# A change to a kernel

A Trainium2 kernel in raw Bass. Each change is traced through the code before it is run; then its result is given, and at the end why.

## The inputs

From the reference program:

~~~python
D_MODEL = 1024
BATCH = 1
SEQ = 256
DEPTH = 2
DEC_BATCH = 1
DEC_SEQ = 1024
PAST_LEN = 256
GRID_W = 64
EPS = 1e-6
ADA_CHUNKS = 6
DN_HEADS = 4
DN_DK = 128
DN_DV = 128
DN_CONV = 3
DN_CHUNK = 64
QK_WIDTH = DN_HEADS * DN_DK
V_WIDTH = DN_HEADS * DN_DV
POOL_WINDOWS = (2, 4, 8, 16)
POOL_GROUPS = 4
POOL_WIDTH = D_MODEL // 2
POOL_GW = POOL_WIDTH // POOL_GROUPS
OFF_Z = 2 * QK_WIDTH + V_WIDTH
OFF_AB = OFF_Z + V_WIDTH
OFF_POOL = OFF_AB + 4 * DN_HEADS
MIX0_IN = OFF_POOL + POOL_WIDTH
HY_WIDTH = D_MODEL
HY_ORDER = 2
HY_SHORT = 3
HY_EMB = 33
HY_BANDS = (HY_EMB - 1) // 2
HY_FFN = 64
HY_MAX_DECAY = math.log(1e-2) / 0.3
HY_MIN_DECAY = math.log(1e-2) / 1.5
FFN_HIDDEN = 2816
FFN_CONV = 3
kernel_name = 'hybrid_deltanet_pool_hyena_diffusion_step'
~~~

The reference program's inputs, by name, type and shape:

~~~text
x_prompt: float32 [1, 256, 1024]
x_sample: float32 [1, 1024, 1024]
state_l0_fwd: float32 [1, 4, 128, 128]
state_l0_bwd: float32 [1, 4, 128, 128]
c: float32 [1, 1024]
c_ctx: float32 [1024]
l0_ada_w: float32 [1024, 6144]
l0_ada_b: float32 [6144]
l0_norm1: float32 [1024]
l0_w_in: float32 [1024, 2576]
l0_dn_conv_w: float32 [3, 1536]
l0_dn_a_log: float32 [2, 4]
l0_dn_dt_bias: float32 [2, 4]
l0_dn_norm_w: float32 [128]
l0_pool_w: float32 [4, 128, 128]
l0_pool_scale: float32 [512]
l0_w_out: float32 [1024, 1024]
l0_norm2: float32 [1024]
l0_ffn_up: float32 [1024, 5632]
l0_ffn_conv_w: float32 [3, 3, 2816]
l0_ffn_conv_b: float32 [2816]
l0_ffn_down: float32 [2816, 1024]
l1_ada_w: float32 [1024, 6144]
l1_ada_b: float32 [6144]
l1_norm1: float32 [1024]
l1_w_in: float32 [1024, 3072]
l1_hy_short_w: float32 [3, 3072]
l1_hy_short_b: float32 [3072]
l1_hy_w1: float32 [33, 64]
l1_hy_b1: float32 [64]
l1_hy_w2: float32 [64, 64]
l1_hy_b2: float32 [64]
l1_hy_w3: float32 [64, 64]
l1_hy_b3: float32 [64]
l1_hy_w4: float32 [64, 4096]
l1_hy_freq: float32 [64]
l1_hy_bias: float32 [2, 1024]
l1_w_out: float32 [1024, 1024]
l1_norm2: float32 [1024]
l1_ffn_up: float32 [1024, 5632]
l1_ffn_conv_w: float32 [3, 3, 2816]
l1_ffn_conv_b: float32 [2816]
l1_ffn_down: float32 [2816, 1024]
final_norm: float32 [1024]
~~~

## The kernel

This version passes the check below. Parts that the changes do not touch are left out, as marked.

~~~python
import math
from contextlib import ExitStack
import concourse.bass as bass
import numpy as np
from concourse import mybir
F32 = mybir.dt.float32
F32R = mybir.dt.float32r
ALU = mybir.AluOpType
ACT = mybir.ActivationFunctionType
AX = mybir.AxisListType
P = 128
D = 1024
KD = D // P
NS, NP_ = 1024, 256
N = NS + NP_
NT = N // P
# ... lines 17 to 19 left out
HEADS = 4
# ... lines 21 to 30 left out
EMB = 33
HC = 256
NCH = D // HC
LEVELS = 7
# ... lines 35 to 67 left out
    for name, L in (("s", NS), ("p", NP_)):
# ... lines 69 to 115 left out
    def __init__(self, sem, names, rounds=1, before=0):
        self.sem, self.names, self.rounds, self.before = sem, list(names), rounds, before
        self.index = {s: i for i, s in enumerate(self.names)}
        assert len(self.index) == len(self.names)
        self.made = 0
    def at(self, step, round_=0):
        return self.before + round_ * len(self.names) + self.index[step] + 1
    def end(self):
        return self.before + self.rounds * len(self.names)
    def did(self, step, round_=0):
        self.made += 1
        assert self.before + self.made == self.at(step, round_), (self.names, step, round_, self.made)
        return self.sem, 1
def build(nc, A, OUT):
    with ExitStack() as ctx:
# ... lines 131 to 133 left out
        PS = ctx.enter_context(nc.psum_tensor("PS", [P, 8, 512], F32))
# ... lines 135 to 170 left out
        def bcast(ap, n):
            return ap.unsqueeze(2).to_broadcast([ap.shape[0], ap.shape[1], n])
        def over(ap, n):
            return ap.unsqueeze(1).to_broadcast([P, n, ap.shape[1]])
        used = {}
        def steps(name, names, rounds=1):
            handle, before = used.get(name) or (sem(name), 0)
            s = Steps(handle, names, rounds, before)
            used[name] = handle, s.end()
            return s
# ... lines 181 to 185 left out
            def at(self, k):
                return self.sem, self.before + 16 * k
# ... lines 188 to 254 left out
        def load_x(r, slots, pairs):
# ... lines 256 to 261 left out
            def bank(t):
                return pairs[t % len(pairs)]
# ... lines 264 to 269 left out
            def turn(eng, t):
                eng.wait_ge(s_x[t % slots], 16 * (t // slots + 1))
                for half, who in ((0, ve), (1, ac)):
                    if t >= len(pairs):
                        eng.wait_ge(who.sem, who.at(("lo", "hi")[half], t - len(pairs)))
                    for k in range(4):
                        kk = 4 * half + k
                        m = eng.transpose(PS[:, bank(t) + half, k * P:(k + 1) * P], XR[t % slots][:, kk * P:(kk + 1) * P], ident)
                    m.then_inc(*pe.did(("lo", "hi")[half], t))
            def low_channels(eng, t):
                eng.wait_ge(pe.sem, pe.at("lo", t))
                eng.tensor_copy(XT[:, 0:4, t * P:(t + 1) * P], PS[:, bank(t), :].rearrange("p (k t) -> p k t", t=P)).then_inc(*ve.did("lo", t))
                eng.wait_ge(ac.sem, ac.at("square", t))
                eng.tensor_reduce(SS[:, t:t + 1], SQX[t % 2], AX.X, ALU.add).then_inc(*ve.did("sum", t))
            def high_channels(eng, t):
# ... lines 285 to 289 left out
                eng.activation(XT[:, 4:8, t * P:(t + 1) * P], PS[:, bank(t) + 1, :].rearrange("p (k t) -> p k t", t=P), ACT.Copy).then_inc(*ac.did("hi", t))
# ... lines 291 to 316 left out
        def _(pe):
# ... lines 318 to 332 left out
            for t in range(NT):
                x_turn(pe, t)
                if t in ADA_BEHIND:
                    n = ADA_BEHIND.index(t)
# ... lines 337 to 341 left out
        def _(ve):
# ... lines 343 to 347 left out
            for t in range(NT):
                x_low(ve, t)
                if t in ADA_BEHIND:
                    rows(ADA_BEHIND.index(t))
            ve.wait_ge(peT0.sem, peT0.end())
            ve.wait_ge(ac0.sem, ac0.at("cols1"))
            ve.tensor_tensor(MOD[:, 0, 0:16], PS[:, 4, 0:32].rearrange("p (m j) -> p m j", j=2), bcast(vec("l0_ada_b", 0, 16), 2), ALU.add)\
# ... lines 355 to 358 left out
            ve.tensor_tensor(SCALE_A[:, 0], SCALE_A[:, 0], bcast(vec("l0_norm1", 0, 8), 2), ALU.mult).then_inc(*veM.did("scale"))
            ve.tensor_copy(SCALE_A[:, 4], bcast(vec("final_norm", 0, 8), 2)).then_inc(*veM.did("last"))
# ... lines 361 to 363 left out
        def norm(prev, x_ready, squares, which, shift, early, order=range(KD)):
# ... lines 365 to 385 left out
            def _(eng):
# ... lines 387 to 392 left out
                for b, (a, n) in enumerate(CHUNKS):
                    m = eng.matmul(PS[:, 3 + b, 0:n], ones, DIAG[:, a // P:(a + n) // P, :].rearrange("p t c -> p (t c)"), start=True, stop=True)
                m.then_inc(*pe.did("spread"))
            def slot(k):
                return SQ[1 + k % 2 if k else 0]
            @program("ac")
            def _(eng):
                for k, f in enumerate(order):
# ... lines 401 to 403 left out
                    eng.activation(slot(k), XT[:, f, :], ACT.Square).then_inc(*ac.did("sq", k))
# ... lines 405 to 417 left out
            def _(eng):
# ... lines 419 to 421 left out
                eng.tensor_tensor(DIAG, over(ident, NT), bcast(SS, P), ALU.mult).then_inc(*ve.did("diag"))
# ... lines 423 to 436 left out
            def _(eng):
                for k in range(1, KD):
# ... lines 439 to 441 left out
                    eng.tensor_tensor(SQ[0], SQ[0], slot(k), ALU.add).then_inc(*poS.did(f"add{k}"))
# ... lines 443 to 447 left out
        def first_norm(prev, shift, early):
# ... lines 449 to 465 left out
            def _(eng):
                eng.wait_ge(ve.sem, ve.at("diag"))
                for b, (a, n) in enumerate(CHUNKS):
# ... lines 469 to 484 left out
            def _(eng):
# ... lines 486 to 489 left out
                eng.tensor_tensor(DIAG, over(ident, NT), bcast(SS, P), ALU.mult).then_inc(*ve.did("diag"))
# ... lines 491 to 511 left out
        def weight_ring(region, count, raws=2, slots=None):
            RAW, HI, LO = slots or ([region.take(1024) for _ in range(raws)], [region.half(1024) for _ in range(2)], [region.half(1024) for _ in range(2)])
            class Ring:
# ... lines 515 to 523 left out
                def view(self, slot, shape):
                    return slot[:, 0:shape[0] * shape[1]].rearrange("p (a b) -> p a b", b=shape[1])
# ... lines 526 to 543 left out
        def product(eng, bank, weights, halves_of, first, last):
            wh, wl = weights
            xh, xl = halves_of
            for n_, (w, x) in enumerate(((wh, xh), (wh, xl), (wl, xh))):
                for b, (a, n) in enumerate(CHUNKS):
                    m = eng.matmul(PS[:, bank + b, 0:n], w, x[:, a:a + n], start=first and n_ == 0, stop=last and n_ == 2)
# ... lines 550 to 552 left out
        def mixer_even(before_norm, prev, h_ready, early):
            x_r = Region(XT_AT, HT_AT)
            PO, KT = x_r.take(HEADS, N), x_r.take(HEADS, N)
# ... lines 556 to 564 left out
            ABS, GG, BT, TA = r.take(NT, 16), r.take(NT, 8), r.take(NT, 8), r.take(NT, 8)
            DTB, ALOG = r.take(8), r.take(8)
            SQM, LVM = r.take(6, P), late.take(2, LEVELS, P)
# ... lines 568 to 571 left out
            WU = GAP + NS + GAP + NP_ + GAP
# ... lines 573 to 584 left out
            dest = {"q": QT, "k": KT, "v": VT}
# ... lines 586 to 595 left out
            def fetch_half(eng, h):
                if h >= 2:
                    eng.wait_ge(peB.sem, peB.at("rows", h - 2))
                layer, m = divmod(NA + h // 2, 12)
# ... lines 600 to 620 left out
            def modulation(eng):
# ... lines 622 to 630 left out
                for i in range(1, 2):
                    layer, second = divmod(i, 2)
# ... lines 633 to 635 left out
                for i in range(1, 2):
                    layer, second = divmod(i, 2)
                    eng.tensor_tensor(SCALE_A[:, i], SCALE_A[:, i], bcast(vec(f"l{layer}_norm{second + 1}", 0, 8), 2), ALU.mult).then_inc(*veB.did(f"scale{i}"))
            norm_tiles = [(KT, g, 1.0) for g in range(4)] + [(QT, g, float(P) ** -0.5) for g in range(4)]
# ... lines 640 to 661 left out
            for g, w in enumerate(WINDOWS):
# ... lines 663 to 667 left out
            def _(eng):
                for i, (kind, g, at) in enumerate(tiles):
# ... lines 670 to 674 left out
                    if i == 1:
# ... lines 676 to 681 left out
                        eng.dma_start(SQM, A["k_squares"][:, 2 * P:8 * P].rearrange("p (a b) -> p a b", b=P)).then_inc(s_small, 16)
# ... lines 683 to 706 left out
            def gates(eng):
                eng.wait_ge(veG.sem, veG.at("abs"))
                eng.activation(TA, TA, ACT.Exp, scale=-1.0).then_inc(*acG.did("exp_a"))
                eng.wait_ge(acG.sem, acG.at("exp_a"))
                eng.activation(TA, TA, ACT.Ln, bias=1.0).then_inc(*acG.did("ln"))
                eng.activation(pair(BT), a_cols[:, :, :, 1, :], ACT.Exp, scale=-1.0).then_inc(*acG.did("sig"))
                eng.wait_ge(s_small, 64)
                eng.activation(ALOG, ALOG, ACT.Exp).then_inc(*acG.did("a"))
            @program("pe")
            def _(eng):
                for i in range(n_t):
# ... lines 718 to 722 left out
                    for k in range(KD):
# ... lines 724 to 734 left out
                        if 0 <= n < N_L2 and k == KD - 1:
                            eng.wait_ge(acR.sem, acR.at("s", n))
                            eng.matmul(PSF[:, SUM:SUM + NP_], ones, SQ[:, NS:N], start=True, stop=True).then_inc(*peN.did("p", n))
# ... lines 738 to 768 left out
            def _(eng):
                ended(eng, *prev)
                eng.wait_ge(veZ.sem, veZ.end())
                for i, (kind, g, _) in enumerate(tiles):
# ... lines 773 to 776 left out
                    if 0 <= i - 7 < N_L2:
# ... lines 778 to 781 left out
                        eng.activation(RB[:, 0:NS], PSF[:, SUM:SUM + NS], ACT.Sqrt, bias=eps).then_inc(*acR.did("s", i - 7))
                        eng.wait_ge(peN.sem, peN.at("p", i - 7))
                        eng.activation(RB[:, NS:N], PSF[:, SUM:SUM + NP_], ACT.Sqrt, bias=eps).then_inc(*acR.did("p", i - 7))
# ... lines 785 to 801 left out
                    for a, n, j in GROUPS:
# ... lines 803 to 806 left out
                        elif kind == "ab":
                            m = eng.activation(PAD[0:16, a:a + n], PSF[0:16, 1536 * (i % 2) + a:1536 * (i % 2) + a + n], ACT.Copy)
                        elif kind == "z":
# ... lines 810 to 829 left out
            def _(eng):
# ... lines 831 to 833 left out
                for g, w in enumerate(WINDOWS):
                    eng.wait_ge(ac.sem, ac.at("p", g))
                    src = UPAD
                    for i in range(doubled[g]):
                        if i:
                            eng.wait_ge(ve.sem, ve.at(f"pool{g}.d{i - 1}"))
                        elif g:
# ... lines 841 to 882 left out
            def _(eng):
# ... lines 884 to 887 left out
                eng.tensor_tensor(pair(GG), a_cols[:, :, :, 0, :], pair(over(DTB, NT)), ALU.add).then_inc(*veG.did("dt"))
                eng.wait_ge(veG.sem, veG.at("dt"))
                eng.scalar_tensor_tensor(TA, GG, -1.0, GG, ALU.mult, ALU.max).then_inc(*veG.did("abs"))
                eng.wait_ge(acG.sem, acG.at("a"))
                eng.scalar_tensor_tensor(GG, GG, 0.0, TA, ALU.max, ALU.add).then_inc(*veG.did("g"))
                eng.wait_ge(veG.sem, veG.at("g"))
                eng.scalar_tensor_tensor(GG, GG, -1.0, over(ALOG, NT), ALU.mult, ALU.mult).then_inc(*veG.did("ga"))
# ... lines 895 to 907 left out
            B = [{nm: buf(nm) for nm in ("S", "L", "M0", "M1", "X", "Y", "R", "QK", "QD", "KD", "VB", "VN")} for _ in range(2)]
            C = [{nm: late.take(4) for nm in ("gc", "gl", "eg", "egl", "cd", "nb")} for _ in range(2)]
            IT = NT
            LV = range(1, LEVELS)
            RAW0, HI0, LO0 = late.take(1024), late.half(1024), late.half(1024)
            w = Region(late_at, late_at + 4096)
            RAW1, HI1, LO1, SS = w.take(1024), w.half(1024), w.half(1024), w.take(HEADS * NT)
            OUT_ORDER = list(range(HEADS, KD)) + list(range(HEADS))
            ring_out = weight_ring(None, KD, 2, ([RAW0, RAW1], [HI0, HI1], [LO0, LO1]))
            w_out = A["l0_w_out"].rearrange("(k p) n -> p k n", p=P)
            def load_out(eng, i):
                m = OUT_ORDER[i]
# ... lines 920 to 935 stand in the diff
                first, count = (0, NS // P) if it < NS // P else (NS // P, NP_ // P)
                return it if d == 0 else first + count - 1 - (it - first)
            def cols(it, d):
                c = chunk(it, d)
                return slice(c * P, (c + 1) * P)
            def bank(d, b):
                return PS[:, 4 * d + b, :].rearrange("p (h t) -> p h t", t=P)
            LAST = (P - 1, 0)
            @program("sp")
            def _(eng):
                ended(eng, *part1)
                eng.dma_start(LVM.rearrange("p a b c -> p (a b c)"), A["k_level"]).then_inc(s_mask, 16)
                for d, name in enumerate(("state_l0_fwd", "state_l0_bwd")):
                    eng.dma_start(B[d]["S"], A[name][0].rearrange("h k v -> k h v")).then_inc(s_state, 16)
                for i in range(2):
                    eng.wait_ge(s_z[i], 32)
                load_out(eng, 0)
                for d in range(2):
                    eng.wait_ge(pe_d[d].sem, pe_d[d].at("vt", NS // P - 1))
                eng.dma_start(VT[:, :, 0:NS], z_dram[:, :, 0:NS].rearrange("h p n -> p h n")).then_inc(s_zb, 16)
                for d, name in enumerate(("new_f", "new_b")):
# ... lines 957 to 970 stand in the diff
                eng.wait_ge(s_small, 64)
                def heads(d, b, f):
                    for hd in range(HEADS):
                        m = f(bank(d, b)[:, hd, :], hd)
                    return m
                for stage, d, it in SCHEDULE:
# ... lines 977 to 988 stand in the diff
                        heads(d, 3, lambda o, hd: eng.transpose(o, KT[:, hd, cs], ident)).then_inc(*pe.did("kt", it))
                        eng.wait_ge(ve.sem, ve.at("gl", it))
                        eng.wait_ge(ac.sem, ac.at("eq", it))
                        heads(d, 0, lambda o, hd: eng.transpose(o, VT[:, hd, cs], ident)).then_inc(*pe.did("vt", it))
                    elif stage == "inverse":
                        eng.wait_ge(ve.sem, ve.at("x", it))
                        heads(d, 3, lambda o, hd: eng.transpose(o, bf["X"][:, hd, :], ident)).then_inc(*pe.did("xt", it))
                    elif v and stage[0] == "r":
                        if v == 1:
                            eng.wait_ge(ac.sem, ac.at("y", it))
                        else:
                            eng.wait_ge(ve.sem, ve.at(f"y{v - 1}", it))
                        eng.wait_ge(po.sem, po.at(f"lm{v}", it))
                        lm = bf[f"M{v % 2}"]
                        heads(d, 0, lambda o, hd: eng.matmul(o, lm[:, hd, :], bf["Y"][:, hd, :], start=True, stop=True)).then_inc(*pe.did(f"r{v}", it))
                        if v > 1:
                            heads(d, 1, lambda o, hd: eng.transpose(o, bf["Y"][:, hd, :], ident)).then_inc(*pe.did(f"t{v}", it))
# ... lines 1006 to 1027 stand in the diff
                ended(eng, *part1, *part2)
                eng.wait_ge(s_small, 64)
                for stage, d, it in SCHEDULE:
                    pe, ve, ac, po, bf, cc, c = pe_d[d], ve_d[d], ac_d[d], po_d[d], B[d], C[d], chunk(it, d)
                    v = int(stage[1:]) if stage[1:].isdigit() else 0
# ... lines 1033 to 1040 stand in the diff
                        tt("ta", bf["L"], bank(d, 0), bcast(cc["gc"], P), ALU.subtract)
                        eng.wait_ge(ve.sem, ve.at("ta", it))
                        tt("tb", bf["QK"], bf["L"], over(SQM[:, 3 + 2 * d, :], HEADS), ALU.add)
                        tt("tc", bf["L"], bf["L"], over(SQM[:, 2 + 2 * d, :], HEADS), ALU.add)
                        tt("gl", cc["gl"], bank(d, 0)[:, :, LAST[d]], cc["gc"], ALU.subtract)
                    elif stage == "scores":
                        eng.wait_ge(ac.sem, ac.at("ea", it))
                        eng.wait_ge(pe.sem, pe.at("qk", it))
                        tt("l", bf["L"], bf["L"], bank(d, 1), ALU.mult)
                        tt("qk", bf["QK"], bf["QK"], bank(d, 2), ALU.mult)
                    elif stage == "mask":
                        beta = BT[:, c, 4 * d:4 * d + 4]
                        eng.wait_ge(ac.sem, ac.at("egl", it))
                        eng.scalar_tensor_tensor(cc["nb"], cc["eg"], -1.0, beta, ALU.mult, ALU.mult).then_inc(*ve.did("nb", it))
                        eng.wait_ge(pe.sem, pe.at("kt", it))
# ... lines 1056 to 1063 stand in the diff
                            eng.wait_ge(ve.sem, ve.at("x", it))
                            eng.wait_ge(ac.sem, ac.at("y", it))
# ... lines 1066 to 1078 stand in the diff
                        twin = [j for j in range(IT) if chunk(j, 1 - d) == c][0]
                        if twin < it:
                            eng.wait_ge(ve_d[1 - d].sem, ve_d[1 - d].at("o", twin))
                            tt("o", o, o, bank(d, 1), ALU.add)
                        else:
# ... lines 1084 to 1096 stand in the diff
                ended(eng, *part1, *part2)
                for stage, d, it in SCHEDULE:
                    pe, ve, ac, bf, cc = pe_d[d], ve_d[d], ac_d[d], B[d], C[d]
                    v = int(stage[1:]) if stage[1:].isdigit() else 0
                    if (d, it) == (0, 0) and stage in POOL_AT_STAGE:
# ... lines 1102 to 1113 stand in the diff
                        eng.wait_ge(pe.sem, pe.at("xt", it))
                        eng.activation(bf["Y"], bank(d, 3), ACT.Copy).then_inc(*ac.did("y", it))
                    elif v and stage[0] == "r":
                        eng.wait_ge(pe.sem, pe.at(f"r{v}", it))
                        eng.activation(bf["R"], bank(d, 0), ACT.Copy).then_inc(*ac.did(f"r{v}", it))
                        if v > 1:
                            eng.wait_ge(pe.sem, pe.at(f"t{v}", it))
                            eng.activation(bf["X"], bank(d, 1), ACT.Copy).then_inc(*ac.did(f"x{v}", it))
                    elif stage == "new":
                        eng.wait_ge(pe.sem, pe.at("vn", it))
                        eng.activation(bf["VN"], bank(d, 0), ACT.Copy).then_inc(*ac.did("vn", it))
            @program("po")
            def _(eng):
                ended(eng, *part1, *part2)
                eng.wait_ge(s_mask, 16)
                for stage, d, it in SCHEDULE:
                    pe, ve, ac, po, bf, c = pe_d[d], ve_d[d], ac_d[d], po_d[d], B[d], chunk(it, d)
                    v = int(stage[1:]) if stage[1:].isdigit() else 0
                    if (d, it) == (0, 0) and stage in POOL_AT_STAGE:
                        pool_lo(eng, POOL_AT_STAGE.index(stage))
                    if (stage, d, it) == ("start", 0, NS // P):
                        ring_out.lo(eng, 0)
                    if stage == "scores":
                        eng.wait_ge(ve.sem, ve.at("l", it))
# ... lines 1138 to 1153 stand in the diff
            PIECES = [(i, b) for i in range(HEADS) for b in range(len(CHUNKS))]
            peH = steps("pe_head", ["t"], HEADS)
            peHb = steps("pe_head_over", ["b"], len(PIECES))
            acH = steps("ac_head", ["sq"], HEADS)
            acHr = steps("ac_head_root", ["root"])
            acHi = steps("ac_headhi", ["hi"], HEADS)
            veH = steps("ve_head", [f"gate{i}" for i in range(HEADS)] + ["inv", "diag0", "diag1"] + [f"mul0{b}" for b in range(3)]
                        + ["diag2"] + [f"mul1{b}" for b in range(3)] + ["diag3"] + [f"mul{i}{b}" for i in (2, 3) for b in range(3)])
# ... lines 1162 to 1164 left out
            def _(eng):
                ended(eng, *part3)
                eng.dma_start(ZT[:, :, NS:N], z_dram[:, :, NS:N].rearrange("h p n -> p h n")).then_inc(s_zb, 16)
# ... lines 1168 to 1174 left out
            def _(eng):
                ended(eng, *part3)
# ... lines 1177 to 1223 left out
            def _(eng):
                ended(eng, *part3)
# ... lines 1226 to 1239 left out
            def _(eng):
                ended(eng, *part3)
# ... lines 1242 to 1248 left out
                def diagonal(i):
                    if i >= 2:
                        eng.wait_ge(peHb.sem, peHb.at("b", 3 * (i - 2) + 2))
                    eng.tensor_tensor(DIAG[i % 2], over(ident, NT), bcast(SS[:, NT * i:NT * (i + 1)], P), ALU.mult).then_inc(*veH.did(f"diag{i}"))
                def scale(i):
                    for b, (at, n) in enumerate(CHUNKS):
                        q = PIECES.index((i, b))
# ... lines 1256 to 1266 left out
                for i, m in enumerate(OUT_ORDER):
# ... lines 1268 to 1275 left out
            def _(eng):
                ended(eng, *part3)
# ... lines 1278 to 1284 left out
            def x_ready(eng, k):
                eng.wait_ge(veP.sem, veP.at("p", OUT_ORDER.index(k)))
# ... lines 1287 to 1331 left out
        def conv_glu(layer, before_norm, prev, h_ready, early):
# ... lines 1333 to 1339 left out
            for j in range(KH):
                items += [("a", j, 0), ("g", j, 0)]
                for g, tiles in enumerate(GROUPS_OF):
                    if j == min(tiles[-1] + (1 if len(tiles) == 3 else 2), KH - 1):
                        items += [("d", g, m) for m in range(4)]
            at = {it: i for i, it in enumerate(items)}
# ... lines 1346 to 1361 left out
            veD = steps("ve_resffn", ["s0", "p0", "s1", "p1"], 4 * len(GROUPS_OF))
# ... lines 1363 to 1372 left out
            def _(eng):
                ended(eng, *before_norm)
                for i, (kind, j, m) in enumerate(items):
# ... lines 1376 to 1393 left out
            def _(eng):
                for i, (kind, j, mp) in enumerate(items):
# ... lines 1396 to 1405 left out
                    if kind in "ag":
                        for k in range(KD):
# ... lines 1408 to 1413 left out
                            if k == 1 and NQ:
                                eng.wait_ge(s_aw[2], 16 * (q + 2))
                                for kk in range(KD):
                                    lane = kk % LANES
                                    m = eng.matmul(PS[32 * lane:32 * lane + 32, 6 + q % 2, 0:P], CW[:, kk, :], QW[:, kk, :], start=kk < LANES, stop=kk >= KD - LANES)
# ... lines 1419 to 1429 left out
                    for half in range(2):
# ... lines 1431 to 1434 left out
                        for n, tl in enumerate(tiles):
                            (hh, _), (hl, _) = HIDS[tl % SLOTS]
                            cs = slice(half * P, (half + 1) * P)
                            m = product(eng, 3 * half, (w[0][:, n, cs], w[1][:, n, cs]), (hh, hl), n == 0, n == len(tiles) - 1)
# ... lines 1439 to 1442 left out
            def _(eng):
                ended(eng, *prev)
                eng.wait_ge(veZ.sem, veZ.end())
                for i, (kind, j, m) in enumerate(items):
# ... lines 1447 to 1452 left out
                    if kind == "a":
# ... lines 1454 to 1457 left out
                        eng.activation(inner, psum(0, NS).rearrange("p (r c) -> p r c", c=GRID_W), ACT.Copy).then_inc(*ac.did("grid", j))
                        eng.activation(PAD[:, GRID + 1:GRID + 1 + NP_], PSF[:, NS:N], ACT.Copy).then_inc(*ac.did("line", j))
# ... lines 1460 to 1462 left out
                    elif kind == "g":
# ... lines 1464 to 1469 left out
            def _(eng):
                ended(eng, *prev)
                for i, (kind, j, m) in enumerate(items):
# ... lines 1473 to 1478 left out
            def _(eng):
                ended(eng, *prev)
                eng.memset(PAD, 0.0).then_inc(*veZ.did("pad"))
                for i, (kind, j, mp) in enumerate(items):
                    if kind == "d" and j == len(GROUPS_OF) - 1 and mp == 0 and NQ:
                        eng.wait_ge(peQt.sem, peQt.end())
                        for odd in range(2):
# ... lines 1486 to 1488 left out
                            eng.tensor_tensor(out, two, bcast(bias, 2), ALU.add).then_inc(*veQ.did(f"mod{odd}"))
# ... lines 1490 to 1494 left out
                        for i_ in (2, 3):
                            eng.tensor_tensor(SCALE_A[:, i_], SCALE_A[:, i_], bcast(vec(f"l1_norm{i_ - 1}", 0, 8), 2), ALU.mult).then_inc(*veQ.did(f"scale{i_}"))
                    if kind == "a":
                        grid = PAD[:, 0:GRID].rearrange("p (r c) -> p r c", c=GRID_W + 2)
                        acc = CV[j % 2][:, 0:NS].rearrange("p (r c) -> p r c", c=GRID_W)
# ... lines 1500 to 1510 left out
                        for k in range(3):
                            w = vec(w_name, (3 + k) * KH + j)
                            src, dst = PAD[:, GRID + k:GRID + k + NP_], CV[j % 2][:, NS:N]
# ... lines 1514 to 1518 left out
                    elif kind == "g":
# ... lines 1520 to 1538 left out
        T_OF = {"s": NS // P, "p": NP_ // P}
        FIRST = {"s": 0, "p": NS // P}
        LEAVES = {"s": range(8), "p": range(2)}
# ... lines 1542 to 1570 left out
        def tree(eng, st, tag, rnd, R, r0, Q, q0, K, T):
            run = chain(eng, st, tag, rnd)
            run(eng.tensor_tensor, row(K, 0, 4), row(R, r0, 4), row(R, r0 + 4, 4), ALU.add)
            run(eng.tensor_tensor, row(K, 4, 4), row(R, r0, 4), row(R, r0 + 4, 4), ALU.subtract)
# ... lines 1575 to 1602 left out
        def matrices(table, leaf, inverse):
# ... lines 1604 to 1607 left out
            return [[cos, neg], [sin, cos]] if inverse else [[cos, sin], [neg, cos]]
        def transform(eng, bank, M, rhs):
            for o in range(2):
                for i in range(2):
                    m = eng.matmul(PS[:, bank, o * HC:(o + 1) * HC], M[i][o], rhs[i], start=i == 0, stop=i == 1)
            return m
        def mixer_hyena(before_norm, prev, h_ready, early):
            x_r, r = Region(XT_AT, HT_AT), Region(W_AT, ARENA)
            FW = r.take(25, P)
# ... lines 1617 to 1620 left out
            SP_ = r.take(4, P)
# ... lines 1622 to 1678 left out
            place = {(id(st), step, rnd): q for q, (st, step, rnd) in enumerate(small)}
# ... lines 1680 to 1686 left out
            def leaf_slot(f, g, l):
                count = f * len(ALL_LEAVES) + ALL_LEAVES.index((g, l))
                return LEAF[count % len(LEAF)], s_leaf[count % len(LEAF)], 16 * (count // len(LEAF))
            w_in = A["l1_w_in"].rearrange("(k p) n -> p k n", p=P)
            def tile_of(n):
                c, i = divmod(n, 6)
                kind, half = divmod(i, 2)
                return c, kind, half, 8 * kind + 2 * c + half
            @program("sp")
            def _(eng):
# ... lines 1697 to 1702 left out
                for dst, name in ((FEAT[0:EMB, 0:2 * NS], "k_feat_s"), (FEAT[0:EMB, 2 * NS:NPOS], "k_feat_p"), (MLPW[0:EMB, 0, :], "l1_hy_w1"),
# ... lines 1704 to 1711 left out
                for n in range(n_t + 1):
# ... lines 1713 to 1717 left out
                    if n in LEAF_AT:
                        f = LEAF_AT[n]
                        for q, (g, l) in enumerate(ALL_LEAVES):
# ... lines 1721 to 1729 left out
                    if n % 4 == 1 and 5 <= n < 18:
# ... lines 1731 to 1739 left out
                        cs = slice(c * HC, (c + 1) * HC)
                        eng.dma_start(W4[0:FFN64, :, :], A["l1_hy_w4"].rearrange("k (a c) -> k a c", a=4)[:, :, cs]).then_inc(s_c, 16)
                        eng.dma_start(DELTA, A["k_delta"][0, cs].partition_broadcast(P)).then_inc(s_c, 16)
                        eng.dma_start(BIAS[0:1, :, :], A["l1_hy_bias"][:, cs].unsqueeze(0)).then_inc(s_c, 16)
            @program("pe")
            def _(eng):
                def mlp(f, c):
                    if f == 0 and c == 0:
                        eng.wait_ge(s_mlp, 80)
                    kk = EMB if f == 0 else FFN64
# ... lines 1750 to 1754 left out
                    eng.matmul(PS[0:FFN64, small_bank(veM_, "arg", i), :], MLPW[0:kk, f, :], src[0:kk, c * 512:(c + 1) * 512],
                               start=True, stop=True).then_inc(*peM.did("t", i))
                def tap(f, g, b):
                    c, order = JOBS[f]
                    eng.wait_ge(s_c, 48 * (c + 1))
                    base = 0 if g == "s" else 2 * NS
                    wait_bank(eng, veF[g], f"k{b}", f)
                    bank = small_bank(veF[g], f"k{b}", f)
                    for u in range(2):
                        at = 2 * b + u
                        m = eng.matmul(PS[:, bank, u * HC:(u + 1) * HC], HD[0:FFN64, base + at * P:base + (at + 1) * P],
                                       W4[0:FFN64, 2 * (at // T_OF[g]) + order, :], start=True, stop=True)
                    m.then_inc(*peX[g].did(f"tap{b}", f))
                def leaf(f, g, l):
# ... lines 1769 to 1771 left out
                    if l in LEAVES[g]:
                        wait_bank(eng, acF[g], f"h{l}", f)
                        M = matrices(FW, l, False)
                        if l == 0:
                            M = [[M[0][0], SP_[:, 0, :]], [M[1][0], SP_[:, 2, :]]]
                        transform(eng, small_bank(acF[g], f"h{l}", f), M, [T[:, 2 * l, :], T[:, 2 * l + 1, :]]).then_inc(*peF[g].did(f"h{l}", f))
                        return
                    wait_bank(eng, acF[g], "hx", f)
                    bank = small_bank(acF[g], "hx", f)
                    for i in range(2):
                        m = eng.matmul(PS[:, bank, 0:HC], SP_[:, 1 + 2 * i, :], T[:, i, :], start=i == 0, stop=i == 1)
                    m.then_inc(*peF[g].did("hx", f))
                def turn(n):
                    eng.wait_ge(veW.sem, veW.at("c2", n))
                    for tt in range(NT):
                        at = 1 + tt * P + (2 if tt >= NS // P else 0)
                        m = eng.transpose(PS[:, 3 * (n % 2) + tt // 4, (tt % 4) * P:(tt % 4 + 1) * P], CV[n % 2][:, at:at + P], ident)
# ... lines 1789 to 1983 left out
            for g in "sp":
                L = LEAVES[g]
# ... lines 1986 to 2059 left out
            def _(eng):
# ... lines 2061 to 2065 left out
                for k, (c, order) in enumerate(QUEUE):
                    if k + 1 < nj:
                        for g in "ps":
                            eng.wait_ge(veC[g].sem, veC[g].at(taken(g, last_leaf(g)), k))
                            eng.dma_start(HB[g], filt_dram[g][JOBS.index(QUEUE[k + 1])]).then_inc(s_h[g], 16)
# ... lines 2071 to 2089 left out
            def _(eng):
                def inverse(g, l, k):
# ... lines 2092 to 2160 left out
            def _(eng):
                def multiply(g, rnd):
                    ve, K, T, H = veC[g], KB2[rnd % 2][g], TB2[rnd % 2][g], HB[g]
                    eng.wait_ge(s_h[g], 16 * (rnd + 1))
                    for l, n in BATCH[g]:
                        bank = bank_of(g, "z", l)
# ... lines 2167 to 2206 left out
            x_ready, part3 = project(A["l1_w_out"], done, done, 1, (s_x, 32))
            return x_ready, done + part3
        before, early = prev, {}
# ... lines 2210 to 2212 left out
        before, early = prev, {}
# ... lines 2214 to 2321 left out
def kernel(**inputs):
# ... lines 2323 to 2326 left out
    for name, a in {**inputs, **constants()}.items():
        a = np.ascontiguousarray(a)
        arrays[f"in_{name}"] = a
        A[name] = nc.dram_tensor(f"in_{name}", a.shape, mybir.dt.from_np(a.dtype), kind="ExternalInput").ap()
# ... lines 2331 to 2335 left out
~~~

## The check

Each version is built for the chip and then run in the instruction-level simulator with its race detector on. The run must end, and the outputs must be finite and agree with the reference within bounds. A version can fail by a data race, a semaphore race, a deadlock, NaN or inf, wrong values, a read of memory that it has not written, or a refusal by the build. The simulator fills memory that was never written with NaN and refuses most reads of bytes that still belong to an earlier tile.

## Change 1, to the kernel above

~~~diff
--- before.py
+++ after.py
@@ -920,16 +920,17 @@
                 ring_out.load(eng, i, w_out[:, :, m * P:(m + 1) * P], (KD, P))
             pn = ["gb", "gc", "kk", "qk", "kt", "vt", "xt"]
             for v in LV:
-                pn += [f"r{v}"] + ([f"t{v}"] if v > 1 else []) + [f"u{v}"]
-            pn += ["ks", "vn", "o", "ds"]
-            vn = ["gu", "gc", "ta", "tb", "tc", "gl", "l", "qk", "nb", "kd", "vb", "x"]
+                pn += [f"r{v}"] + ([f"t{v}"] if v > 1 else []) + [f"u{v}"] + (["ks"] if v == 1 else [])
+            pn += ["vn", "o", "ds"]
+            vn = ["gc", "ta", "tb", "tc", "gl", "l", "qk", "nb", "kd", "vb", "x"]
             for v in LV:
-                vn += [f"y{v}"]
-            vn += ["r1", "r2", "o", "s1", "s2"]
+                vn += [f"y{v}"] + (["rhs"] if v == 1 else [])
+            vn += ["o", "s1", "s2"]
             pe_d = [steps(f"pe_dn{d}", pn, IT) for d in "fb"]
             ve_d = [steps(f"ve_dn{d}", vn, IT) for d in "fb"]
-            ac_d = [steps(f"ac_dn{d}", ["eb", "ea", "cd", "eq", "eg", "egl", "y"] + [f"{t}{v}" for v in LV for t in "rx" if t == "r" or v > 1] + ["vn"], IT) for d in "fb"]
-            po_d = [steps(f"po_dn{d}", ["lb", "lm0", "qd"] + [f"lm{v}" for v in LV], IT) for d in "fb"]
+            gu_d = [steps(f"ve_dn_rates{d}", ["gu"], IT) for d in "fb"]
+            ac_d = [steps(f"ac_dn{d}", ["cd", "eq", "eb", "ea", "eg", "egl", "y"] + [f"{t}{v}" for v in LV for t in "rx" if t == "r" or v > 1] + ["vn"], IT) for d in "fb"]
+            po_d = [steps(f"po_dn{d}", ["lb", "lm0", "lm1", "qd"] + [f"lm{v}" for v in LV[1:]], IT) for d in "fb"]
             s_state, s_new = sem("state_landed"), sem("state_stored")
             s_zb = sem("z_back")
             def chunk(it, d):
@@ -957,14 +958,21 @@
                     eng.wait_ge(ve_d[d].sem, ve_d[d].end())
                     eng.dma_start(OUT[name][0].rearrange("h k v -> k h v"), B[d]["S"]).then_inc(s_new, 16)
                 eng.wait_ge(s_new, 32)
-            STAGES = ["start", "decay", "rates", "exps", "scores", "mask", "inverse"] + [f"{k}{v}" for v in LV for k in "ru"] + ["state", "new", "out"]
-            LAG = 3
+            LEVEL_STAGES = [f"{k}{v}" for v in LV for k in "ru"]
+            OTHER_STAGES = ["new", "start", "outa", "outb", "ds", "decay", "kk", "qk", "scores", "mask", "inverse", ""]
+            NEXT_FROM = OTHER_STAGES.index("decay")
             POOL_AT_STAGE = ["u1", "u2", "u3", "u4"]
             SCHEDULE = []
-            for slot in range(IT * len(STAGES) + LAG):
-                for d, at in ((0, slot), (1, slot - LAG)):
-                    if 0 <= at < IT * len(STAGES):
-                        SCHEDULE.append((STAGES[at % len(STAGES)], d, at // len(STAGES)))
+            for half in range(-1, 2 * IT + 1):
+                for at, stage in enumerate(LEVEL_STAGES):
+                    levels, others = [], []
+                    for d in range(2):
+                        it, in_other = divmod(half - d, 2)
+                        if not in_other:
+                            levels.append((stage, d, it))
+                        else:
+                            others.append((OTHER_STAGES[at], d, it + (at >= NEXT_FROM or OTHER_STAGES[at] == "start")))
+                    SCHEDULE += [e for e in levels + others if e[0] and 0 <= e[2] < IT]
             @program("pe")
             def _(eng):
                 ended(eng, *part1, *part2)
@@ -977,12 +985,15 @@
                     pe, ve, ac, po, bf, cs = pe_d[d], ve_d[d], ac_d[d], po_d[d], B[d], cols(it, d)
                     v = int(stage[1:]) if stage[1:].isdigit() else 0
                     if stage == "decay":
-                        eng.wait_ge(ve.sem, ve.at("gu", it))
+                        eng.wait_ge(gu_d[d].sem, gu_d[d].at("gu", it))
                         if it:
                             eng.wait_ge(ac.sem, ac.at("vn", it - 1))
+                            eng.wait_ge(ve.sem, ve.at("s2", it - 1))
                         eng.matmul(PS[:, 4 * d, :], ones, bf["R"].rearrange("p h t -> p (h t)"), start=True, stop=True).then_inc(*pe.did("gb", it))
                         eng.matmul(PS[:, 4 * d + 3, 0:4], SQM[:, d, :], GG[:, chunk(it, d), 4 * d:4 * d + 4], start=True, stop=True).then_inc(*pe.did("gc", it))
+                    elif stage == "kk":
                         heads(d, 1, lambda o, hd: eng.matmul(o, KT[:, hd, cs], KT[:, hd, cs], start=True, stop=True)).then_inc(*pe.did("kk", it))
+                    elif stage == "qk":
                         heads(d, 2, lambda o, hd: eng.matmul(o, KT[:, hd, cs], QT[:, hd, cs], start=True, stop=True)).then_inc(*pe.did("qk", it))
                     elif stage == "scores":
                         eng.wait_ge(ve.sem, ve.at("gc", it))
@@ -1006,22 +1017,26 @@
                     elif v:
                         eng.wait_ge(ac.sem, ac.at(f"r{v}" if v == 1 else f"x{v}", it))
                         heads(d, 2, lambda o, hd: eng.matmul(o, bf["X"][:, hd, :], bf["R"][:, hd, :], start=True, stop=True)).then_inc(*pe.did(f"u{v}", it))
-                    elif stage == "state":
-                        if it:
-                            eng.wait_ge(ve.sem, ve.at("s2", it - 1))
-                        else:
-                            eng.wait_ge(s_state, 32)
-                        heads(d, 3, lambda o, hd: eng.matmul(o, KT[:, hd, cs], bf["S"][:, hd, :], start=True, stop=True)).then_inc(*pe.did("ks", it))
+                        if v == 1:
+                            if it:
+                                eng.wait_ge(ve.sem, ve.at("s2", it - 1))
+                            else:
+                                eng.wait_ge(s_state, 32)
+                            heads(d, 3, lambda o, hd: eng.matmul(o, KT[:, hd, cs], bf["S"][:, hd, :], start=True, stop=True)).then_inc(*pe.did("ks", it))
                     elif stage == "new":
-                        eng.wait_ge(ve.sem, ve.at("r2", it))
-                        heads(d, 0, lambda o, hd: eng.matmul(o, bf["Y"][:, hd, :], bf["R"][:, hd, :], start=True, stop=True)).then_inc(*pe.did("vn", it))
-                    elif stage == "out":
-                        eng.wait_ge(ac.sem, ac.at("vn", it))
-                        eng.wait_ge(po.sem, po.at("qd", it))
-                        def out(o, hd):
+                        eng.wait_ge(ve.sem, ve.at(f"y{LV[-1]}", it))
+                        heads(d, 0, lambda o, hd: eng.matmul(o, bf["Y"][:, hd, :], bf["VB"][:, hd, :], start=True, stop=True)).then_inc(*pe.did("vn", it))
+                    elif stage in ("outa", "outb"):
+                        if stage == "outa":
+                            eng.wait_ge(ac.sem, ac.at("vn", it))
+                            eng.wait_ge(po.sem, po.at("qd", it))
+                        for hd in ((0, 1) if stage == "outa" else (2, 3)):
+                            o = bank(d, 1)[:, hd, :]
                             eng.matmul(o, bf["S"][:, hd, :], bf["QD"][:, hd, :], start=True, stop=False)
-                            return eng.matmul(o, bf["VN"][:, hd, :], bf["QK"][:, hd, :], start=False, stop=True)
-                        heads(d, 1, out).then_inc(*pe.did("o", it))
+                            m = eng.matmul(o, bf["VN"][:, hd, :], bf["QK"][:, hd, :], start=False, stop=True)
+                        if stage == "outb":
+                            m.then_inc(*pe.did("o", it))
+                    elif stage == "ds":
                         heads(d, 2, lambda o, hd: eng.matmul(o, bf["KD"][:, hd, :], bf["VN"][:, hd, :], start=True, stop=True)).then_inc(*pe.did("ds", it))
             @program("ve")
             def _(eng):
@@ -1033,8 +1048,10 @@
                     def tt(step, out, a, b, op):
                         eng.tensor_tensor(out, a, b, op).then_inc(*ve.did(step, it))
                     if stage == "start":
-                        tt("gu", bf["R"], over(SQM[:, d, :], HEADS), bcast(GG[:, c, 4 * d:4 * d + 4], P), ALU.mult)
-                    elif stage == "rates":
+                        if it:
+                            eng.wait_ge(pe.sem, pe.at(f"u{LV[-1]}", it - 1))
+                        eng.tensor_tensor(bf["R"], over(SQM[:, d, :], HEADS), bcast(GG[:, c, 4 * d:4 * d + 4], P), ALU.mult).then_inc(*gu_d[d].did("gu", it))
+                    elif stage == "kk":
                         eng.wait_ge(pe.sem, pe.at("gc", it))
                         eng.tensor_copy(cc["gc"], PS[:, 4 * d + 3, 0:4]).then_inc(*ve.did("gc", it))
                         eng.wait_ge(ve.sem, ve.at("gc", it))
@@ -1056,8 +1073,15 @@
                         tt("kd", bf["KD"], bank(d, 3), bcast(cc["egl"], P), ALU.mult)
                         eng.wait_ge(pe.sem, pe.at("vt", it))
                         tt("vb", bf["VB"], bank(d, 0), bcast(beta, P), ALU.mult)
+                    elif stage == "inverse":
                         eng.wait_ge(po.sem, po.at("lm0", it))
                         tt("x", bf["X"], over(ident, HEADS), bf["M0"], ALU.subtract)
+                    elif stage == "r2":
+                        eng.wait_ge(pe.sem, pe.at("ks", it))
+                        eng.wait_ge(ve.sem, ve.at("vb", it))
+                        for hd in range(HEADS):
+                            m = eng.scalar_tensor_tensor(bf["VB"][:, hd, :], bank(d, 3)[:, hd, :], cc["nb"][:, hd:hd + 1], bf["VB"][:, hd, :], ALU.mult, ALU.add)
+                        m.then_inc(*ve.did("rhs", it))
                     elif v and stage[0] == "u":
                         eng.wait_ge(pe.sem, pe.at(f"u{v}", it))
                         if v == 1:
@@ -1066,13 +1090,8 @@
                         else:
                             eng.wait_ge(ve.sem, ve.at(f"y{v - 1}", it))
                         tt(f"y{v}", bf["Y"], bf["Y"], bank(d, 2), ALU.subtract)
-                    elif stage == "state":
-                        eng.wait_ge(pe.sem, pe.at("ks", it))
-                        tt("r1", bf["R"], bank(d, 3), bcast(cc["nb"], P), ALU.mult)
-                        eng.wait_ge(ve.sem, ve.at("r1", it))
-                        tt("r2", bf["R"], bf["R"], bf["VB"], ALU.add)
-                    elif stage == "out":
-                        eng.wait_ge(pe.sem, pe.at("ds", it))
+                    elif stage == "outb":
+                        eng.wait_ge(pe.sem, pe.at("o", it))
                         o = OT[:, :, cols(it, d)]
                         if it == 0:
                             eng.wait_ge(poP.sem, poP.end())
@@ -1084,13 +1103,16 @@
                             eng.tensor_copy(o, bank(d, 1)).then_inc(*ve.did("o", it))
                         if it == NS // P - 1:
                             eng.memset(bf["S"], 0.0).then_inc(*ve.did("s1", it))
-                            eng.wait_ge(ve.sem, ve.at("s1", it))
-                            eng.memset(bf["S"], 0.0).then_inc(*ve.did("s2", it))
                         else:
                             if it:
                                 eng.wait_ge(ve.sem, ve.at("s2", it - 1))
                             tt("s1", bf["S"], bf["S"], bcast(cc["cd"], P), ALU.mult)
-                            eng.wait_ge(ve.sem, ve.at("s1", it))
+                    elif stage == "ds":
+                        eng.wait_ge(pe.sem, pe.at("ds", it))
+                        eng.wait_ge(ve.sem, ve.at("s1", it))
+                        if it == NS // P - 1:
+                            eng.memset(bf["S"], 0.0).then_inc(*ve.did("s2", it))
+                        else:
                             tt("s2", bf["S"], bf["S"], bank(d, 2), ALU.add)
             @program("ac")
             def _(eng):
@@ -1102,12 +1124,14 @@
                         pool_hi(eng, POOL_AT_STAGE.index(stage))
                     if (stage, d, it) == ("start", 0, NS // P):
                         ring_out.hi(eng, 0)
-                    if stage == "exps":
+                    if stage == "kk":
+                        eng.wait_ge(pe.sem, pe.at("gb", it))
+                        eng.activation(cc["cd"], bank(d, 0)[:, :, LAST[d]], ACT.Exp).then_inc(*ac.did("cd", it))
+                        eng.activation(bf["QD"], bank(d, 0), ACT.Exp).then_inc(*ac.did("eq", it))
+                    elif stage == "qk":
                         eng.wait_ge(ve.sem, ve.at("gl", it))
                         eng.activation(bf["QK"], bf["QK"], ACT.Exp).then_inc(*ac.did("eb", it))
                         eng.activation(bf["L"], bf["L"], ACT.Exp, scale=-1.0).then_inc(*ac.did("ea", it))
-                        eng.activation(cc["cd"], bank(d, 0)[:, :, LAST[d]], ACT.Exp).then_inc(*ac.did("cd", it))
-                        eng.activation(bf["QD"], bank(d, 0), ACT.Exp).then_inc(*ac.did("eq", it))
                         eng.activation(cc["eg"], cc["gc"], ACT.Exp).then_inc(*ac.did("eg", it))
                         eng.activation(cc["egl"], cc["gl"], ACT.Exp).then_inc(*ac.did("egl", it))
                     elif stage == "inverse":
@@ -1138,16 +1162,17 @@
                         eng.tensor_tensor(bf["L"], bf["L"], bcast(BT[:, c, 4 * d:4 * d + 4], P), ALU.mult).then_inc(*po.did("lb", it))
                         eng.wait_ge(po.sem, po.at("lb", it))
                         eng.tensor_tensor(bf["M0"], bf["L"], over(LVM[:, d, 0, :], HEADS), ALU.mult).then_inc(*po.did("lm0", it))
+                        eng.tensor_tensor(bf["M1"], bf["L"], over(LVM[:, d, 1, :], HEADS), ALU.mult).then_inc(*po.did("lm1", it))
                     elif stage == "inverse":
                         eng.wait_ge(ac.sem, ac.at("eq", it))
                         eng.tensor_tensor(bf["QD"], bf["QD"], QT[:, :, cols(it, d)], ALU.mult).then_inc(*po.did("qd", it))
-                    elif v and stage[0] == "r":
-                        if v == 2:
+                    elif v and v + 1 in LV and stage[0] == "r":
+                        if v == 1:
                             eng.wait_ge(ve.sem, ve.at("x", it))
-                        if v > 2:
-                            eng.wait_ge(pe.sem, pe.at(f"r{v - 2}", it))
-                        eng.tensor_tensor(bf[f"M{v % 2}"], bf["L"], over(LVM[:, d, v, :], HEADS), ALU.mult).then_inc(*po.did(f"lm{v}", it))
-            part3 = pe_d + ve_d + ac_d + po_d
+                        else:
+                            eng.wait_ge(pe.sem, pe.at(f"r{v - 1}", it))
+                        eng.tensor_tensor(bf[f"M{(v + 1) % 2}"], bf["L"], over(LVM[:, d, v + 1, :], HEADS), ALU.mult).then_inc(*po.did(f"lm{v + 1}", it))
+            part3 = pe_d + ve_d + gu_d + ac_d + po_d
             h = Region(W_AT, W_AT + HEADS * N)
             SQ2, DIAG = [h.take(N) for _ in range(2)], [h.take(NT, P) for _ in range(2)]
             ZT = VT
~~~

### Trace

1. The hunks in order.
- Step lists: `ks` follows `u1`; `r1`/`r2` of VE become one `rhs`; `gu` moves to a new semaphore pair `gu_d`; ACT order becomes cd, eq, eb, ea, eg, egl; Pool gains an early `lm1`.
- SCHEDULE: half-periods replace the LAG of 3.
- PE: `decay` splits into decay/kk/qk and gains a wait on `s2`; `ks` moves into u1; `vn` reads VB, not R; `out` splits into outa/outb/ds.
- VE: `gu` waits `u6`; kk, inverse, r2, outb and ds are new homes for its work.
- ACT: `cd`, `eq` read bank 0 at kk. Pool: M0/M1 run one level ahead. `part3` gains `gu_d`.

2. Schedule by hand. LEVELS = 7, so LV = 1..6, with 12 level stages and 12 other stages; NEXT_FROM = 5.
- half = -1: d=0 gives divmod(-1,2) = (-1,1), so start and decay..inverse run with it 0, and new, outa, outb, ds have it -1 and drop out. d=1 gives (-1,0), dropped.
- half = 0: d=0 levels 0; d=1 prepares it 0.
- half = 9: d=0 does new 4, start 5, outa/outb/ds 4, decay..inverse 5; d=1 runs levels 4.
- half = 20: d=1 gives (9,1), so new, outa, outb, ds run for 9, and start 10 is filtered.
All ten rounds of both directions are covered.

3. Do the `did` asserts hold? PE per d: gb, gc | kk | qk | kt, vt | xt | r1 | u1, ks | r2, t2 | u2 ... u6 | vn | o | ds, equal to `pn`. VE: gc, ta, tb, tc, gl | l, qk | nb, kd, vb | x | y1 | rhs (r2) | y2..y6 | o, s1 | s2, equal to `vn`. `start` of round it+1 falls between y6 and o, but counts on `gu_d`, so it does not disturb the list. ACT: cd, eq | eb, ea, eg, egl | y | r1, r2, x2, ... | vn. Pool: lb, lm0, lm1 | qd | lm2 (at r1) .. lm6 (at r5). All match.

4. Deadlock? Every wait must name a schedule entry at or before the waiter. `decay` waits gu (start), vn (new), s2 (ds): indices 1, 0, 4 against 5. PE scores waits gc, gl, eq, from kk. VE scores waits ea and qk, from qk. VE inverse waits lm0 (scores); in the same stage x feeds xt and xt feeds y, a chain without return. r2 waits y1 and lm2, both earlier. Twin wait: outb(0,it) is in half 2it+1 and outb(1,twin) in 2twin+2, earlier when twin < it; for d=1, 2it+2 against 2twin+1. No cycle among the printed waits.

5. R. `start` writes R for it+1. Last readers were the `u6` matmuls of it, and `eng.wait_ge(pe.sem, pe.at(f"u{LV[-1]}", it - 1))` covers them and, through x6, ACT's R write. `vn` no longer reads R, so writing it beside `new` is safe. ACT `r1` writes R only after pe `r1`, behind `gb`, the reader of gu's data.

6. VB. `rhs` reads bank 3, `nb` and VB, and writes VB in place per head. The waits on `ks` and `vb` cover the bank and, as nb precedes vb in the count, the scalars, as the Trainium skill's VectorE page requires for a same-engine read-after-write of a [P,1] operand. Each head touches its own 128 columns. PE `vn` waits y6, later than rhs on the same in-order engine and semaphore. The operands are one PSUM tensor, one SBUF tensor and a pointer scalar: legal. The algebra is (ks·nb)+vb, as before. The allocator `buf` is left out, so VB's dtype as a matmul operand cannot be read.

7. Bank 3. gc is copied, then kt waits ve gc; kd reads kt; xt waits x, after kd; ACT y reads xt; r1 waits y, so ks in u1 is behind it. rhs reads ks, and the next gc waits s2, which follows rhs. Closed.

8. Banks 1 and 2. The o matmuls follow y6, hence x6's read of bank 1. VE reads o, then s1 and s2; decay waits s2 before the next kk and qk overwrite banks 1 and 2. ds writes bank 2 after y6 read it, and s2 is its reader. In outa/outb each head's pair of matmuls stays adjacent in the bank, so one head's start flag cannot break another's open accumulation.

9. S. s1 scales S in place after `pe.at("o", it)`, which covers ks and both halves of the output. s2 waits ds and s1. Round 7 memsets in both places, still with a wait between. ks of it+1 waits s2. ks of round 0 waits `s_state` 32; s1 of round 0 inherits that through o.

10. cd and QD moved early. cd of it+1 overwrites what s1 of it reads; ACT waits gb of it+1, issued after s2 of it: closed by the new line in `decay`. eq overwrites QD, read by the o matmuls: same line. QK's new write by tb follows `o`, waited at outb. L's last reader lm6 precedes r6.

11. M0 and M1. M1 at scores: last reader r5 of the previous round, far behind the wait on `l`. lm2 writes M0 after x read it. lm3 writes M1 after r1; lm4 writes M0 after r2; lm6 writes M0 after r4. In general `r{v-1}` is the last reader of M((v+1)%2). Closed.

12. Bank 0. vn writes after y6, hence after ACT r6. gb waits vn's evacuation. vt waits both gl and eq, so PE never overwrites a reader. But is ACT against VE ordered? ACT at kk waits only gb, then reads bank 0 for cd and eq; VE at kk waits gc and reads bank 0 for ta and gl. Formerly cd and eq stood behind `ve.at("gl")`. Now two engines can read one bank together. The skill's PSUM page says this pairing, reads included, raises PSUM_COLLISION on silicon. No bytes are changed by either, so as a memory race it has no write. Whether the simulator's detector counts read against read is not shown. This one stays open.

13. Side hooks. pool_hi/pool_lo still fire at u1..u4 of (0,0), in half 0, before outb(0,0) waits `poP.end()`. ring_out's hi and lo fire at start (0,8), which exists in half 15. SP's VT reload waits vt of round 7 on both directions, unaffected. `part3` includes gu_d, so later phases await R's last write.

14. Weighing. Ordering, step lists, buffer reuse and values all close. The riskiest new access is the early ACT write of cd/QD, closed by `eng.wait_ge(ve.sem, ve.at("s2", it - 1))` in decay. The remaining doubt is the read-read sharing of bank 0, a possible B if the detector models it, and next the unseen `buf`. The forecast is a pass.

Verdict before the run: it passes the check (chance of passing: 72 in 100).

### Result

The version failed with a data race.

~~~text
PsumBankConflict: PSUM bank conflict (core 0): DVE READ(PS) and the earlier Activation READ(PS) both use PSUM bank 0, partitions 0-31, and nothing orders them: the earlier instruction is Activation instruction #192 and engine DVE is only synchronized with Activation instructions through #190.
Prior Instruction I-28253 : ACT Activation out=[dt.float32@piece72_121_set:[[512, 128], [1, 512]]] in=[dt.float32@PS_set:[[4096, 128], [1, 512]], 0, 1, 0] func=ActivationFunctionType.Exp  update:S[ac_dnf]++1
Current Instruction I-22756 : DVE TensorTensor wait:S[ve_dnf]>=1 out=[dt.float32@piece65_114_set:[[512, 128], [1, 512]]] in=[dt.float32@PS_set:[[4096, 128], [1, 512]], dt.float32@piece88_137_set:[[4, 128], [1, 4], [0, 128]]] op=AluOpType.subtract  update:S[ve_dnf]++1
~~~

## Trying a fix

Step 12 found this. Activation #192 is the 512-wide `eq` read of bank 0, DVE's TensorTensor is `ta`, synchronized only through #190, before `cd` and `eq`. VE must wait for `eq` before `ta` and `gl`; a `gl` wait on ACT would undo the early reads.

~~~diff
--- before.py
+++ after.py
@@ -1056,4 +1056,5 @@
                         eng.tensor_copy(cc["gc"], PS[:, 4 * d + 3, 0:4]).then_inc(*ve.did("gc", it))
                         eng.wait_ge(ve.sem, ve.at("gc", it))
+                        eng.wait_ge(ac.sem, ac.at("eq", it))
                         tt("ta", bf["L"], bank(d, 0), bcast(cc["gc"], P), ALU.subtract)
                         eng.wait_ge(ve.sem, ve.at("ta", it))
~~~

The wait orders both ACT reads before `ta` and, by VE's program order, before `gl`. ACT issues `cd` and `eq` after waiting only for `gb`, so no cycle arises, and no step count changes. The next round's `cd` is behind `s2` through `gb`. Banks 1, 2 and 3 hand over through PE steps. What remains is a second fault behind this one, in an access or a left-out line that the trace could not reach. Chance of passing: 85 in 100.

The patched version passed the check.

The run confirms that the one added wait clears the conflict, with no deadlock and no second fault behind it; the patched version was not run on a chip. It cures the fault: `cd` and `eq` now precede `ta` and `gl` in either direction. VE gives up overlapping `ta` with those two Exps, which the shared bank forbids anyway. The early ACT reads and the new schedule stay.

## Why change 1 failed

The rule comes from the Trainium skill's PSUM page: two engines may not touch one PSUM bank in the same quadrant unordered, and two reads count. In the kernel before the change, `cd` and `eq` stood after `eng.wait_ge(ve.sem, ve.at("gl", it))`, behind both VE reads of bank 0.

A chip would be harmed too if the reads overlap: the page reports `PSUM_COLLISION`, status 1004 and mostly wrong data for colliding readers.

The trace in hindsight. Step 12 found the pair and noted the lost `gl` wait, then left the place open because no bytes change. The assumption was that the check might ignore read against read. Step 12 itself named the collision on silicon, which was enough to treat the missing order as a fault whatever the check counts.

Step 14 then went wrong twice. "Ordering, step lists, buffer reuse and values all close" contradicts step 12. It also ranks the early ACT write of `cd`/`QD` as the riskiest access, though the riskiest was the bank 0 read. The line it offers, `eng.wait_ge(ve.sem, ve.at("s2", it - 1))`, does close that write against the previous round, but it orders nothing between ACT and VE within round `it`. In round 0 it is not even executed, since it stands under `if it:`.

The end of step 13 is also inexact. `gu_d` covers only VE's last write of R. The last write of R is ACT's `r6` of the last round, which `ac_d` in `part3` covers, so no fault follows.

The recount of the schedule, the step lists and the M0/M1 rotation agrees with the code, and the patched version passed with all of them unchanged. The doubt about `buf` had no part in the failure.

To carry over. When a change moves one engine's PSUM access ahead of a wait on another engine, check that bank and quadrant for the other engines' accesses in the same and the neighbouring rounds, reads included, and name the chain of waits that orders each pair.
